# A change to a kernel

A Trainium2 kernel in Tile for eight cores. Each change is traced through the code before it is run; then its result is given, and at the end why.

## The inputs

From the reference program:

~~~python
D_MODEL = 2048
BATCH = 1
SEQ = 256
DEPTH = 2
GRID_W = 64
CTX_LEN = 256
N_MIXERS = 2
MIXER_MLA = 0
MIXER_FOURIER = 1
N_MLA_LAYERS = (DEPTH + 1) // 2
N_FNO_LAYERS = DEPTH // 2
N_HEADS = 16
Q_LORA = 512
KV_LORA = 512
QK_NOPE = 128
QK_ROPE = 64
V_DIM = 128
ROPE_BASE = 10000.0
Q_BLOCK = 128
SM_SCALE = (QK_NOPE + QK_ROPE) ** -0.5
FNO_GROUPS = 8
FNO_GROUP_DIM = D_MODEL // FNO_GROUPS
D_FF = 5632
CONV_W = 3
NORM_EPS = 1e-6
N_MOD = 6
kernel_name = "hybrid_mla_fnet_convffn_dit"
_drawn_inputs = setup_float32
def setup_float32(seed: int = 0) -> dict:
    key = jax.random.key(0)
    ks = jax.random.split(key, 20)
    nrm = jax.random.normal
    f32 = jnp.float32
    D = D_MODEL
    return {
        "x": nrm(ks[0], (BATCH, SEQ, D), f32),
        "c": nrm(ks[1], (BATCH, D), f32),
        "ctx": nrm(ks[2], (BATCH, CTX_LEN, D), f32),
        "c_ctx": nrm(ks[3], (D,), f32),
        "ada_w": nrm(ks[4], (DEPTH, D, N_MOD * D), f32) * D ** -0.5,
        "ada_b": nrm(ks[5], (DEPTH, N_MOD * D), f32) * 0.02,
        "norm1_g": 1.0 + 0.02 * nrm(ks[6], (DEPTH, D), f32),
        "norm2_g": 1.0 + 0.02 * nrm(ks[7], (DEPTH, D), f32),
        "mla_w_dqkv": nrm(ks[8], (N_MLA_LAYERS, D, Q_LORA + KV_LORA + QK_ROPE), f32) * D ** -0.5,
        "mla_q_norm_g": 1.0 + 0.02 * nrm(ks[9], (N_MLA_LAYERS, Q_LORA), f32),
        "mla_kv_norm_g": 1.0 + 0.02 * nrm(ks[10], (N_MLA_LAYERS, KV_LORA), f32),
        "mla_w_uq": nrm(ks[11], (N_MLA_LAYERS, Q_LORA, N_HEADS * (QK_NOPE + QK_ROPE)), f32) * Q_LORA ** -0.5,
        "mla_w_ukv": nrm(ks[12], (N_MLA_LAYERS, KV_LORA, N_HEADS * (QK_NOPE + V_DIM)), f32) * KV_LORA ** -0.5,
        "mla_w_o": nrm(ks[13], (N_MLA_LAYERS, N_HEADS * V_DIM, D), f32) * (N_HEADS * V_DIM) ** -0.5,
        "fno_w": nrm(ks[14], (N_FNO_LAYERS, D, D), f32) * D ** -0.5,
        "ffn_w_up": nrm(ks[15], (DEPTH, D, 2 * D_FF), f32) * D ** -0.5,
        "ffn_conv_w": nrm(ks[16], (DEPTH, CONV_W, 2 * D_FF), f32) * CONV_W ** -0.5,
        "ffn_conv_b": nrm(ks[17], (DEPTH, 2 * D_FF), f32) * 0.02,
        "ffn_w_down": nrm(ks[18], (DEPTH, D_FF, D), f32) * D_FF ** -0.5,
        "final_norm_g": 1.0 + 0.02 * nrm(ks[19], (D,), f32),
    }
def setup_float32(seed=0):
    import zlib
    import numpy as np
    out = dict(_drawn_inputs(seed))
    spreads = {}
    factors = {'norm1_g': 6.941,
     'norm2_g': 2.841,
     'mla_q_norm_g': 8.0,
     'mla_kv_norm_g': 8.0,
     'ffn_conv_b': 3.589,
     'final_norm_g': 2.922}
    for name, (base, spread) in spreads.items():
        noise = np.random.default_rng([zlib.crc32(name.encode()), seed]).standard_normal(out[name].shape)
        drawn = base * np.exp(spread * noise) if base else spread * noise
        out[name] = __import__('jax').numpy.asarray(drawn.astype(out[name].dtype))
    for name, factor in factors.items():
        out[name] = (out[name] * factor).astype(out[name].dtype)
    return out
def setup_inputs():
    return {k: jnp.asarray(v).astype(jnp.bfloat16) for k, v in setup_float32(0).items()}
~~~

## The kernel

This version passes the check below. Parts that the changes do not touch are left out, as marked.

~~~python
import numpy as np
import ml_dtypes
import contextlib
import concourse.bass as bass
import concourse.tile as tile
from concourse import mybir
BF = mybir.dt.bfloat16
F32 = mybir.dt.float32
F16 = mybir.dt.float16
ALU = mybir.AluOpType
ACTF = mybir.ActivationFunctionType
AX = mybir.AxisListType
DEP = mybir.DependencyInfo(mybir.DependencyClass.Sync, mybir.DependencyReason.DATA)
G8 = [list(range(8))]
A8 = ("core_a", "core_b", "hbm")
D = 2048
EPS = 1e-6
DFF = 5632
FF = DFF // 8
SM = 192 ** -0.5
CAP = 1100000
def input_shard_spec():
# ... lines 23 to 35 left out
def _tables():
# ... lines 37 to 58 left out
    C, S = np.cos(th) / 16.0, np.sin(th) / 16.0
# ... lines 60 to 64 left out
class _K:
    def __init__(self, tc, ins, outs):
        self.tc, self.nc, self.ins, self.outs = tc, tc.nc, ins, outs
        self.loads = []
        self.q = []
        self.pending = None
        self.ncoll = 0
    def load(self, out, in_):
        self.q.append((out, in_))
    def mark(self, name):
        self.q.append(name)
    def gate(self, ins, name):
        self.pending = ins
        self.pump(name)
    def pump(self, name):
        while True:
            e = self.q.pop(0)
            if isinstance(e, str):
                assert e == name, (e, name)
                return
            i = self.issue(*e)
            if self.pending is not None:
                self.tc.add_manual_dep(i.ins, self.pending.ins.name, DEP, reason="gate")
                self.pending = None
    def issue(self, out, in_):
# ... lines 90 to 94 left out
        for prev, m in reversed(self.loads):
            tot += m
            if tot > CAP:
                self.tc.add_manual_dep(i.ins, prev.ins.name, DEP, reason="window")
# ... lines 99 to 101 left out
    def coll(self, outs, sems):
        self.ncoll += 1
        return self.tc.collective(replica_groups=G8, shared_outs=outs, sems=sems)
    def run(self):
# ... lines 106 to 111 left out
        with contextlib.ExitStack() as st:
            P = lambda name, bufs=1: st.enter_context(tc.sbuf_pool(name=name, bufs=bufs))
# ... lines 114 to 118 left out
            ET = mybir.EngineType
            with tc.manual_schedule(engines={ET.PE, ET.Activation, ET.DVE, ET.Pool, ET.SP}):
                self.body(early_d, trig_d, late_d)
    def mm(self, shape=(128, 512), dt=F32):
        return self.psp.tile(list(shape), dt, name="mm", tag="mm")
    def sm(self, shape, dt=F32):
        return self.psm.tile(list(shape), dt, name="smt", tag="smt", bufs=2)
    def warm(self, n):
        ps = self.sm([128, 256])
        for _ in range(int(2 * n)):
            self.nc.tensor.matmul(ps[:], self.fill[:, 0:128], self.fill[:], start=True, stop=True)
    def body(self, early_d, trig_d, late_d):
        tc, nc, ins = self.tc, self.nc, self.ins
        cp, wp, tp = self.cp, self.wp, self.tp
        V, A, T, PL = nc.vector, nc.scalar, nc.tensor, nc.gpsimd
        T_ = lambda shape, dt, name, tag=None: cp.tile(list(shape), dt, name=name, tag=tag or name)
# ... lines 135 to 142 left out
        rc_ = T_([32, 128], BF, "rows_c")
        PL.dma_start(out=rc_[0:16, :], in_=ins["c"].rearrange("o (k p) -> (o k) p", p=128))
        PL.dma_start(out=rc_[16:32, :], in_=ins["c_ctx"].rearrange("(k p) -> k p", p=128))
        A.dma_start(out=early[:], in_=early_d[:, :])
        rows = T_([28, 128], BF, "rows")
        rowsB = T_([14, 128], BF, "rowsB")
        PL.dma_start(out=rows[0:4, :], in_=ins["norm1_g"].rearrange("l (t p) -> (l t) p", p=128))
        gpid = PL.partition_id()
        adab = ins["ada_b"].rearrange("l (m f) -> (l m) f", f=2048)
        for t in range(2):
            PL.dma_start(out=rows[4 + 12 * t : 16 + 12 * t, :],
                         in_=adab[:, t * 128 : t * 128 + 1920][:, bass.ds(gpid * 256, 128)])
        self.fill = early
# ... lines 156 to 158 left out
        pls = [wp.tile([128, 8, 192 + 64 * i], F16, name=f"pl{i}", tag=f"dnw{i}", bufs=1) for i in range(2)]
        rc1 = [wp.tile([128, 8, 192 + 64 * i], F16, name=f"rc1{i}", tag="dnw2" if i else "late", bufs=1) for i in range(2)]
        G = {}
        ada = {}
        def load_ada(l, m, halves=None, brk=None):
            if halves:
                hs_ = [wp.tile([128, 8, 256], BF, name="adah", tag=t, bufs=1) for t in halves]
                sl = lambda k: (hs_[k // 8], k % 8)
            else:
                w = wp.tile([128, 16, 256], BF, name="adaw", tag="adaw", bufs=3)
# ... lines 169 to 183 left out
        wdq = wp.tile([128, 2, 1152], BF, name="wdq", tag="wdq", bufs=1)
# ... lines 185 to 188 left out
        wuq = wp.tile([128, 4, 512], BF, name="wuq")
        usrc = ins["mla_w_uq"].rearrange("o (t p) n -> p (o t) n", p=128)
        self.load(wuq[:, :, 0:384], usrc)
        wukv = wp.tile([128, 4, 512], BF, name="wukv", tag="wukv", bufs=1)
# ... lines 193 to 203 left out
        def load_col(w, src):
            for q in range(4):
                self.load(w[:, q * 4 : q * 4 + 4, :], src[:, q * 4 : q * 4 + 4, :])
        load_ada(0, 2)
        wo = wp.tile([128, 16, 256], BF, name="wo", tag="wo", bufs=1)
        wsrc = ins["mla_w_o"].rearrange("o (t p) n -> p (o t) n", p=128)
        load_ada(0, 4)
        for q in range(4):
            self.load(wo[:, q * 4 : q * 4 + 4, :], wsrc[:, q * 4 : q * 4 + 4, :])
        up, dn = {}, {}
        dnt = wp.tile([128, 2048], BF, name="dnt")
        def load_up(l, g, marks={}):
            c0, n, vo = ((0, 256, 256), (256, 448, 512))[g]
            w = wp.tile([128, 16, vo + n], BF, name=f"up{g}", tag=f"up{g}", bufs=1)
# ... lines 218 to 220 left out
            for t in range(2):
                for r0, h in [(r0, h) for r0 in range(0, 8, m) for h in range(2)] if g or not t else [(r0, h) for h in range(2) for r0 in (0, 4)]:
# ... lines 223 to 231 left out
                        else:
                            self.load(wv[:, t, r0 : r0 + m, h * vo : h * vo + n], src)
            up[l, g] = w
        def load_dn(l):
            src = ins["ffn_w_down"][l]
            ws = []
            for jj in range(3):
                w = wp.tile([128, 2 if jj < 2 else 1, 2048], BF, name="dnw", tag=f"dnw{jj}", bufs=1)
# ... lines 240 to 252 left out
        ones32 = T_([128, 128], F32, "ones32")
        PL.memset(ones32[:], 1.0)
        sst = T_([128, 4], F32, "sst")
        xsq = T_([128, 4, 256], BF, "xsq", "pT0")
        ssp = T_([128, 8], BF, "ssp")
        ssx = T_([128, 8, 8], BF, "ssx")
        for i in (2, 3, 0, 1):
            A.activation(xsq[:, i, :], xtok[:, i // 2, i % 2, :], ACTF.Square, accum_out=sst[:, i : i + 1])
        cps = self.sm([128, 32], BF)
        T.transpose(cps[:], rc_[:, :], ident[0:32, 0:32])
        cs = T_([128, 16, 2], F16, "cs")
# ... lines 264 to 268 left out
        with self.coll([ssx[:]], 1) as cc:
            inc = cc.remote_dma_broadcast_einops(ssx[:], ssp[:], remote_sem=cc.sems[0], repeat="R p f -> S p R f")
            PL.dma_start(out=rowsB[4:8, :], in_=ins["mla_q_norm_g"].rearrange("l (t p) -> (l t) p", p=128))
            PL.dma_start(out=rowsB[8:12, :], in_=ins["mla_kv_norm_g"].rearrange("l (t p) -> (l t) p", p=128))
            PL.dma_start(out=rowsB[0:4, :], in_=ins["norm2_g"].rearrange("l (t p) -> (l t) p", p=128))
            PL.dma_start(out=rowsB[12:14, :], in_=ins["final_norm_g"].rearrange("(t p) -> t p", p=128))
            sel = T_([128, 2, 32], BF, "sel")
            PL.dma_start(out=sel[:], in_=self.sel_d[:, bass.ds(gpid * 64, 64)].rearrange("p (s i) -> p s i", s=2))
            cc.wait_inc(cc.sems[0], inc, acquire=[ssx[:]])
        vec = T_([128, 28], F32, "vec")
# ... lines 279 to 287 left out
        def gemv_mm(l, m, both=False):
            w = ada[l, m]
            n = 2 if both else 1
            ps = self.sm([128, 2, 2])
            for t in range(2):
                for k in range(16):
                    T.matmul(ps[:, t, 0:n], w(k, t), cs[:, k, 0:n],
                             start=k == 0, stop=k == 15)
            gps[l, m] = ps
        def gemv_part(l, m, ks):
            w = ada[l, m]
            if ks[0] == 0:
                gps[l, m] = self.sm([128, 2, 2])
            for t in range(2):
                for k in ks:
                    T.matmul(gps[l, m][:, t, 0:1], w(k, t), cs[:, k, 0:1],
                             start=k == 0 and t == 0, stop=k == 15 and t == 1)
        def gemv_add(l, m, both=False, out=None):
            ps = gps[l, m]
            o = out if out is not None else T_([128, 2, 2], F32, f"mod{l}{m}")
            b = adabv[:, l, m, :]
            if both:
                V.tensor_tensor(o[:], ps[:], b.unsqueeze(2).broadcast_to([128, 2, 2]), ALU.add)
            else:
                V.tensor_tensor(o[:, :, 0], ps[:, :, 0], b, ALU.add)
            mods[l, m] = o
            return o
        def gemv(l, m, both=False, out=None):
            gemv_mm(l, m, both)
            return gemv_add(l, m, both, out)
        def gvec(l, m, g, name, both=False, k=float(D) ** 0.5):
            o = mods[l, m]
            r = T_([128, 2, 2], F32, name)
            gs = T_([128, 2], F32, name + "s")
            V.tensor_scalar(gs[:], g, k, None, ALU.mult)
            for t in range(2):
                n = 2 if both else 1
                V.tensor_scalar(r[:, t, 0:n], o[:, t, 0:n], 1.0, gs[:, t : t + 1], ALU.add, ALU.mult)
            return r
        xps_ = []
        for g in (1, 0):
            xp = self.mm([128, 2, 256], BF)
            for s in range(2):
                for t in range(2):
                    T.transpose(xp[:, t, s * 128 : (s + 1) * 128], xtok[:, g, s, t * 128 : (t + 1) * 128], ident)
            xps_.append(xp)
        gps[0, 1] = self.sm([128, 2, 2])
        for q in range(4):
            for t in range(2):
# ... lines 337 to 341 left out
            if q == 2:
                vps = self.mm([128, 28], BF)
                T.transpose(vps[:], rows[:, :], ident[0:28, 0:28])
                V.tensor_copy(vec[:], vps[:])
# ... lines 346 to 353 left out
        with self.coll([r[:] for r in rc1] + [bpr[:]], 3) as cc:
            def wkv(t, c0):
                return wdq[:, t, c0 : c0 + 128]
            def dq(i, k):
                ev = A.copy if i else V.tensor_copy
                pl = pls[i]
                if k == 0:
                    ps = self.mm([128, 2, 256])
                    for j2 in range(2):
                        j = 2 * i + j2
# ... lines 364 to 368 left out
                else:
                    ps = self.mm()
                    c0 = 512 + (2 * i + k - 1) * 128
                    for t in range(2):
# ... lines 373 to 379 left out
            V.tensor_scalar(r1l[:], sstot[:], 1.0 / D, EPS, ALU.mult, ALU.add)
            PL.tensor_copy(wdq[:, :, 1088:1152], wdq[:, :, 1024:1088])
            PL.tensor_tensor(r1t[:], r1l[:], mhalf[:], ALU.pow)
            incs = []
            for k in range(4):
# ... lines 385 to 399 left out
            def send1(i):
                incs.append(cc.remote_dma_broadcast_einops(rc1[i][:], pls[i][:], remote_sem=cc.sems[i],
                                                           rearrange="R p S f -> S p R f"))
# ... lines 403 to 409 left out
            V.tensor_copy(xT[:], xps_[0][:])
            psB = self.sm([128, 14])
            for j in range(4):
                for t in range(2):
# ... lines 414 to 426 left out
            inc0, inc = incs
            psRB = self.mm([128, 160])
            for s in range(2):
                T.matmul(psRB[:], ones32[:], dgr[:, s, 0:5, :], start=s == 0, stop=s == 1)
            rb1 = T_([128, 5, 32], F32, "rb1", "pT0")
            V.tensor_copy(rb1[:], psRB[:].rearrange("p (c i) -> p c i", i=32))
            psE = self.sm([96, 1])
            for s in range(2):
                T.matmul(psE[:], dgr[:, s, 5:8, :], ones32[:, 0:1], start=s == 0, stop=s == 1)
# ... lines 436 to 438 left out
            for h in range(2):
                qrz[h] = T_([128, 256], F16, f"qrz{h}")
                PL.memset(qrz[h][:], 0.0)
            PL.memset(act[64:128, 5, :], 0.0)
            PL.tensor_copy(wuq[:, :, 384:512].rearrange("p j (h f) -> p j h f", h=2),
                           wuq[:, :, 0:384].rearrange("p j (h f) -> p j h f", h=2)[:, :, :, 128:192])
            cvr = T_([8, 1408], BF, "cvr", "S0")
            for (nm, r0, n) in (("ffn_conv_w", 0, 6), ("ffn_conv_b", 6, 2)):
                src = ins[nm]
                src = src.rearrange("l k (h f) -> (l k) h f", h=2) if n == 6 else src.rearrange("l (h f) -> l h f", h=2)
                PL.dma_start(out=cvr[r0 : r0 + n, 0:1280].rearrange("a (h f) -> a h f", h=2),
                             in_=src[:, :, bass.ds(gpid * FF, 640)])
                PL.dma_start(out=cvr[r0 : r0 + n, 1280:1408].rearrange("a (h f) -> a h f", h=2),
                             in_=src[:, :, bass.ds(gpid * FF + 640, 64)])
            cc.wait_inc(cc.sems[0], inc0, acquire=[rc1[0][:]])
            cc.wait_inc(cc.sems[2], incb, acquire=[bpr[:]])
            cc.wait_inc(cc.sems[1], inc, acquire=[rc1[1][:]])
        for i in range(2):
            PL.tensor_tensor(trig[:, i * 256 : (i + 1) * 256].rearrange("p (a b) -> p a b", a=4),
                             trig_c[:, i, 0:4].unsqueeze(2).broadcast_to([128, 4, 64]),
                             trig_c[:, i, 4:68].unsqueeze(1).broadcast_to([128, 4, 64]), ALU.mult)
# ... lines 460 to 466 left out
        late = wp.tile([128, 1536], BF, name="late", tag="late", bufs=1)
        self.load(late[:, 0:512], late_d[:, :])
        fno = wp.tile([128, 16, 256], BF, name="fno", tag="wo", bufs=1)
# ... lines 470 to 479 left out
        rck = wp.tile([128, 8, 320], F16, name="rck", tag="up1", bufs=1)
        with self.coll([rcq[:], rck[:]], 2) as cc:
            vps = self.sm([128, 14], BF)
            T.transpose(vps[:], rowsB[:, :], ident[0:14, 0:14])
            V.tensor_copy(vecB[:], vps[:])
# ... lines 485 to 497 left out
            V.tensor_tensor(brb[:, 384:448].rearrange("p (g i) -> p g i", g=2),
                            bs[:, 12:14].unsqueeze(2).broadcast_to([128, 2, 32]), rb1[:, 3:5, :], ALU.mult)
            psA = [self.mm([128, 192 + 64 * i]) for i in range(2)]
            def rowsum(i):
                for r in range(8):
                    T.matmul(psA[i][:], ident, rc1[i][:, r, :], start=r == 0, stop=False)
            def rowshift(i):
                T.matmul(psA[i][:], ident, brb[:, 192 * i : 448 if i else 192], start=False, stop=True)
                A.activation(csq[:, i * 192 : (i + 1) * 192], psA[i][:, 0:192], ACTF.Square)
            def colgain(i):
                V.tensor_tensor(cg[:, i * 6 : i * 6 + 6, :], psA[i][:, 0:192].rearrange("p (a i) -> p a i", i=32),
                                gg[:, i * 2 : i * 2 + 2, :].rearrange("p j g -> p (j g)").unsqueeze(2).broadcast_to([128, 6, 32]),
                                ALU.mult)
# ... lines 511 to 514 left out
            colgain(0)
            psC = self.sm([96, 1])
            for j in range(4):
                T.matmul(psC[:], csq[:, j * 96 : (j + 1) * 96], ones[:, 0:1], start=j == 0, stop=j == 3)
# ... lines 519 to 523 left out
            A.activation(dum[:, 1:2], dum[:, 2:3], ACTF.Exp)
            psK = self.sm([128, 32])
            T.matmul(psK[:], rotT, krx[:], start=True, stop=True)
            colgain(1)
            V.reciprocal(r2[:], r2l[:])
            dg2 = T_([96, 96], F32, "dg2")
            V.tensor_scalar(dg2[:], ident[0:96, 0:96], r2[:], None, ALU.mult)
            psR = self.mm([128, 96])
            T.matmul(psR[:], ones32[0:96, :], dg2[:], start=True, stop=True)
            V.tensor_tensor(m2k[:, 256:288], psA[1][:, 192:224], rb1[:, 0, :], ALU.mult)
# ... lines 534 to 544 left out
            inck = cc.remote_dma_broadcast_einops(rck[:], m2k[:], remote_sem=cc.sems[1], repeat="R p f -> S p R f")
            PL.memset(dnt[64:128, :], 0.0)
            self.warm(6.5)
            gemv_mm(0, 2)
# ... lines 549 to 552 left out
            qn = {}
            qps = self.mm([128, 256])
            for j in range(4):
                T.matmul(qps[:], wuq[:, j, 384:512], cq(j), start=j == 0, stop=j == 3)
            qr = T_([128, 256], F16, "qr")
            A.activation(qr[:], qps[:], ACTF.Copy, scale=SM)
            def qproj(h):
                ps = self.mm([128, 256])
                for j in range(4):
                    T.matmul(ps[:], wuq[:, j, h * 192 : h * 192 + 128], cq(j), start=j == 0, stop=j == 3)
                qn[h] = T_([128, 256], F16, f"qn{h}")
                A.activation(qn[h][:], ps[:], ACTF.Copy, scale=SM)
            qproj(0)
            rot_ps = self.sm([128, 256])
            T.matmul(rot_ps[:], rotT, qr[:], start=True, stop=True)
            t1 = tp.tile([128, 256], F32, name="t1", tag="a0", bufs=3)
            t2 = tp.tile([128, 256], F32, name="t2", tag="a1", bufs=2)
# ... lines 570 to 578 left out
        def conv_mm():
            cvv = T_([128, 11, 8], F32, "cvv")
            cvp = self.sm([128, 11, 8], BF)
            for ct in range(11):
                o = 1280 if ct == 10 else (ct % 2) * 640 + (ct // 2) * 128
                T.transpose(cvp[:, ct, :], cvr[:, o : o + 128], ident[0:8, 0:8])
            cvp_.append((cvv, cvp))
        def conv_ev():
            cvv, cvp = cvp_[0]
            V.tensor_copy(cvv[:], cvp[:])
            self.cw = lambda l, k, ct: cvv[:, ct, l * 3 + k : l * 3 + k + 1]
            self.cb = lambda l, ct: cvv[:, ct, 6 + l : 7 + l]
            for l in range(2):
                csum[l] = T_([128, 11], F32, f"csum{l}")
                V.tensor_reduce(csum[l][:], cvv[:, :, l * 3 : l * 3 + 3], AX.X, ALU.add)
        csum = {}
        rope = rck[:, :, 256:320]
        ckvc = T_([128, 4, 8, 64], F16, "ckvc", "S1")
        for j in range(4):
            PL.tensor_copy(ckvc[:, j, :, :], rck[:, :, j * 64 : j * 64 + 64])
        ckv = lambda j: rck[:, :, j * 64 : j * 64 + 64]
        kn = {}
        def kproj(h):
            ps = self.mm()
            for j in range(4):
                T.matmul(ps[:], wukv[:, j, h * 256 : h * 256 + 128], ckv(j), start=j == 0, stop=j == 3)
            kn[h] = T_([128, 512], F16, f"kn{h}")
            A.copy(kn[h][:], ps[:])
        kproj(0)
        kproj(1)
        vt = T_([128, 4, 256], BF, "vt", "xtok")
        vr = lambda j: wukv[:, j, :].rearrange("p (h f) -> p h f", h=2)[:, :, 128:256]
        oall = [T_([128, 8, 256], BF, f"oall{h}", f"A{h}") for h in range(2)]
        om = [T_([128, 256], BF, f"om{h}") for h in range(2)]
        blocks = [(h, qt) for h in range(2) for qt in range(2)]
        pTs = [T_([128, 4, 256], BF, f"pTt{h}", f"pT{h}") for h in range(2)]
        pss, nms, ps_, dgs, pts = {}, {}, {}, {}, {}
        def scores(b):
            h, qt = b
            ps = self.mm()
            qs = slice(qt * 128, (qt + 1) * 128)
            T.matmul(ps[:], qn[h][:, qs], kn[h][:], start=True, stop=False)
            T.matmul(ps[:], qrz[h][:, qs], rope, start=False, stop=True)
            pss[b] = ps
        def soft1(b):
            nm = tp.tile([128, 1], F32, name="nm", bufs=4)
            V.tensor_reduce(nm[:], pss[b][:], AX.X, ALU.max, negate=True)
            p = tp.tile([128, 512], BF, name="p", bufs=4)
            su = tp.tile([128, 1], F32, name="su", bufs=4)
            A.activation(p[:], pss[b][:], ACTF.Exp, bias=nm[:], accum_out=su[:])
            ps_[b], nms[b] = p, su
        def soft2(b):
            ri = tp.tile([128, 1], F32, name="ri", bufs=4)
            V.reciprocal(ri[:], nms[b][:])
            dgs[b] = tp.tile([128, 128], BF, name="dg", bufs=4)
            PL.tensor_scalar(dgs[b][:], ident, ri[:], None, ALU.mult)
        def soft3(b):
            pt = self.mm([128, 4, 128])
            for kt in range(4):
                T.matmul(pt[:, kt, :], ps_[b][:, kt * 128 : (kt + 1) * 128], dgs[b][:], start=True, stop=True)
            pts[b] = pt
        def soft4(b):
            h, qt = b
            qs = slice(qt * 128, (qt + 1) * 128)
            (A.copy if qt else V.tensor_copy)(pTs[h][:, :, qs], pts[b][:])
        def vproj(kp):
            ps = self.mm([128, 2, 256])
            for k2 in range(2):
                kt = kp * 2 + k2
                for j in range(4):
                    T.matmul(ps[:, k2, :], ckvc[:, j, 2 * kt : 2 * kt + 2, :], vr(j),
                             start=j == 0, stop=j == 3)
            return ps
        def recv_bufs(l):
            return ([T_([128, 8, 258], BF, f"h2r{l}{t}", f"{'BA'[l]}{t}") for t in range(2)], T_([128, 8, 2], BF, f"ssr{l}"))
        h2bufs = {0: recv_bufs(0)}
        astack = contextlib.ExitStack()
        cc = acc = astack.enter_context(self.coll([o[:] for o in oall] + [r[:] for r in h2bufs[0][0]] + [h2bufs[0][1][:]], 5))
        for i, b in enumerate(blocks):
            scores(b)
            soft1(b)
            if i > 1:
                soft2(blocks[i - 2])
        soft2((1, 0))
        def pv(h):
            ops = self.mm([128, 256])
            for kt in range(4):
                T.matmul(ops[:], vt[:, kt, h * 128 : (h + 1) * 128], pTs[h][:, kt, :], start=kt == 0, stop=kt == 3)
            last = (A.copy if h else V.tensor_copy)(om[h][:], ops[:])
            if h:
                self.gate(last, 'e')
            return cc.remote_dma_broadcast_einops(oall[h][:], om[h][:], remote_sem=cc.sems[h],
                                                  repeat="R p f -> S p R f")
        v0 = vproj(0)
        V.tensor_copy(vt[:, 0:2, :], v0[:])
        soft2((1, 1))
        v1 = vproj(1)
        A.copy(vt[:, 2:4, :], v1[:])
        for b in blocks:
            soft3(b)
            soft4(b)
        pv(0)
        inc = pv(1)
        self.warm(2.5)
        gemv(0, 4)
        G2 = gvec(0, 4, n2g(0), "G2_0")
        gemv(0, 3)
        for h in range(2):
            cc.wait_inc(cc.sems[h], inc, acquire=[oall[h][:]])
        A.activation(dum[:, 3:4], dum[:, 2:3], ACTF.Silu)
        def colproj(w, src, pp, done, mid=None):
            for h in range(2):
                for t in range(2):
                    for r in range(8):
                        T.matmul(pp[t][:], w[:, 2 * r + h, t * 128 : (t + 1) * 128], src[h][:, r, :],
                                 start=h == 0 and r == 0, stop=h == 1 and r == 7)
                    if mid:
                        mid(h, t)
                    if h:
                        done(t)
        cw_ = lambda *a: self.cw(*a)
        cb_ = lambda *a: self.cb(*a)
        def ssq_tok(sq):
            ps = self.sm([128, 2])
            for s in range(2):
                for t in range(2):
                    T.matmul(ps[:, s : s + 1], sq[:, t, s * 128 : (s + 1) * 128], ones[:, 0:1],
                             start=t == 0, stop=t == 1)
            return ps
        def rstd_tok(view, name, root=False):
            tot = T_([128, 2], F32, name + "t")
            V.tensor_reduce(tot[:], view.rearrange("p r s -> p s r"), AX.X, ALU.add)
            r = T_([128, 2], F32, name)
            if root:
                V.reciprocal(r[:], tot[:])
                A.activation(r[:], r[:], ACTF.Sqrt)
                return r
            tote = T_([128, 2], F32, name + "e")
            V.tensor_scalar(tote[:], tot[:], D * EPS, None, ALU.add)
            PL.tensor_tensor(r[:], tote[:], mhalf[:, 0:2], ALU.pow)
            return r
        def ffn(l, proj, g1, res, x, Gm, gate, out, gap1, gap2, gap3, post, late_gate=None, tail=None, stack=None, cc=None):
            pay = [T_([128, 258], BF, f"h2p{l}{t}") for t in range(2)]
            for t in range(2):
                V.memset(pay[t][:, 257:258], 0.0)
            rcv, ssr_ = h2bufs[l]
            rG = T_([128, 2, 256], F32, f"rG{l}", "pT0")
            gG = T_([128, 2, 1], F32, f"gG{l}")
            V.tensor_tensor(gG[:], g1[:, :, 0:1], Gm[:, :, 0:1], ALU.mult)
            for t in range(2):
                V.tensor_scalar(rG[:, t, :], res(t), Gm[:, t, 0:1], None, ALU.mult)
            def shift():
                for t in range(2):
                    V.tensor_copy(pay[t][:, 256:257], mods[l, 3][:, t, 0:1])
            if l == 0:
                shift()
            ssy = T_([128, 2], BF, f"ssy{l}")
            sq = tp.tile([128, 2, 256], BF, name="sqx", tag="sqx")
            with contextlib.ExitStack() as own:
                own, sems = stack, (range(2, 5), range(5, 8))[l]
                pp = [self.mm([128, 256]) for _ in range(2)]
                incs = []
                def done(t):
                    V.scalar_tensor_tensor(pay[t][:, 0:256], pp[t][:], gG[:, t, :], rG[:, t, :], ALU.mult, ALU.add)
                    if l == 1 and t == 0:
                        gemv_part(1, 3, range(12, 16))
                        gemv_add(1, 3)
                        shift()
                    incs.append(cc.remote_dma_broadcast_einops(rcv[t][:], pay[t][:], remote_sem=cc.sems[sems[t]],
                                                               repeat="R p f -> S p R f"))
                    V.scalar_tensor_tensor(x[:, t, :], pp[t][:], g1[:, t, 0:1], res(t), ALU.mult, ALU.add)
                    A.activation(sq[:, t, :], x[:, t, :], ACTF.Square)
                proj(pp, done)
                inc = incs[0]
                self.warm(2)
                ps = ssq_tok(sq)
                self.gate(V.tensor_copy(ssy[:], ps[:]), 'fj'[l])
                inc2 = cc.remote_dma_broadcast_einops(ssr_[:], ssy[:], remote_sem=cc.sems[sems[2]], repeat="R p f -> S p R f")
                for t in range(2):
                    cc.wait_inc(cc.sems[sems[t]], inc, acquire=[rcv[t][:]])
                cc.wait_inc(cc.sems[sems[2]], inc2, acquire=[ssr_[:]])
                own.close()
            for f in gap1:
                f()
            if tail:
                for t in range(2):
                    V.tensor_scalar(xF[:, t, :], x[:, t, :], fg[:, t : t + 1], None, ALU.mult)
            rt = rstd_tok(ssr_[:], f"rf{l}")
            dgf = T_([128, 2, 2, 128], BF, f"dgf{l}", "dgf")
            for s in range(2):
                V.tensor_scalar(dgf[:, 0, s, :], ident, rt[:, s : s + 1], None, ALU.mult)
            for s in range(2):
                V.scalar_tensor_tensor(dgf[:, 1, s, :], ident, rt[:, s : s + 1], dgf[:, 0, s, :], ALU.mult, ALU.subtract)
            sv, ups = {}, {}
            def up_mm(cts, t):
                cts = cts if isinstance(cts, (list, range)) else [cts]
                if t == 0:
                    for ct in cts:
                        ups[ct] = self.mm([128, 257])
                m = (8, 2, 4)[(len(cts) > 1) + (cts[0] == 0 and len(cts) > 1)]
                for r0 in range(0, 8, m):
                    for ct in cts:
                        g, o = (0, (ct % 2) * 256 + (ct // 2) * 128) if ct < 4 else (1, 384 if ct == 10 else (ct % 2) * 512 + (ct // 2 - 2) * 128)
                        for r in range(r0, r0 + m):
                            T.matmul(ups[ct][:], up[l, g][:, 2 * r + t, o : o + 128], rcv[t][:, r, 0:257],
                                     start=t == 0 and r == 0, stop=t == 1 and r == 7)
            up_mm([0, 2, 1, 3], 0)
            up_mm(0, 1)
            rps = self.sm([128, 256])
            for i in range(2):
                T.matmul(rps[:], ones[:], dgf[:, i, :, :].rearrange("p s f -> p (s f)"), start=i == 0, stop=i == 1)
            rb = T_([128, 256], F32, f"rb{l}", "kn1")
            A.copy(rb[:], rps[:])
            st, m0s, a1s = {}, {}, {}
            def conv1(ct):
                ps = ups[ct]
                v = tp.tile([128, 258], F32, name="vt_", bufs=3)
                V.tensor_tensor(v[:, 1:257], ps[:, 0:256], rb[:], ALU.mult)
                V.tensor_scalar(v[:, 0:258:257], ps[:, 256:257].broadcast_to([128, 2]), -1.0, None, ALU.mult)
                bb = tp.tile([128, 1], F32, name="bb", bufs=4)
                V.scalar_tensor_tensor(bb[:], ps[:, 256:257], csum[l][:, ct : ct + 1], cb_(l, ct), ALU.mult, ALU.add)
                a0 = tp.tile([128, 256], F32, name="a0", tag="a0", bufs=3)
                A.activation(a0[:], v[:, 1:257], ACTF.Identity, scale=cw_(l, 1, ct), bias=bb[:])
                if ct < 10:
                    m0s[ct] = tp.tile([128, 256], F32, name="m0", bufs=2)
                    A.activation(m0s[ct][:], v[:, 0:256], ACTF.Copy, scale=cw_(l, 0, ct))
                st[ct] = (v, a0)
            def convp(ct):
                if ct < 10:
                    a1s[ct] = tp.tile([128, 256], F32, name="a1", tag="a1", bufs=2)
                    PL.tensor_tensor(a1s[ct][:], st[ct][1][:], m0s[ct][:], ALU.add)
            def conv2(ct):
                v, a0 = st[ct]
                if ct < 10:
                    a1 = a1s[ct]
                else:
                    a1 = tp.tile([128, 256], F32, name="a1", tag="a1", bufs=2)
                    V.scalar_tensor_tensor(a1[:], v[:, 0:256], cw_(l, 0, ct), a0[:], ALU.mult, ALU.add)
                a2 = tp.tile([128, 256], BF, name="a2", bufs=5)
                V.scalar_tensor_tensor(a2[:], v[:, 2:258], cw_(l, 2, ct), a1[:], ALU.mult, ALU.add)
                sv[ct] = a2
                if ct == 10:
                    sg = tp.tile([64, 256], BF, name="sgt", bufs=1)
                    A.activation(sg[:], a2[64:128, :], ACTF.Silu)
                    sv["g", ct] = sg
                elif ct % 2:
                    sg = tp.tile([128, 256], BF, name="sg", bufs=2)
                    A.activation(sg[:], a2[:], ACTF.Silu)
                    sv["g", ct] = sg
            def conv3(ct):
                if ct == 10:
                    V.tensor_tensor(act[0:64, 5, :], sv[10][0:64, :], sv["g", ct][:], ALU.mult)
                elif ct % 2:
                    V.tensor_tensor(act[:, ct // 2, :], sv[ct - 1][:], sv["g", ct][:], ALU.mult)
            for ct in range(11):
                if ct == 5:
                    PL.tensor_copy(up[l, 1][:, :, 448:512], up[l, 1][:, :, 896:960])
                if ct == 4:
                    up_mm(range(4, 9), 0)
                    up_mm(9, 0)
                    up_mm([4, 5], 1)
                elif ct and ct != 5:
                    up_mm(ct, 1)
                if ct == 9:
                    up_mm(10, 0)
                conv1(ct)
                if ct > 0:
                    convp(ct - 1)
                if ct > 1:
                    conv2(ct - 2)
                if ct > 2:
                    conv3(ct - 3)
            conv2(9)
            conv2(10)
            conv3(9)
            conv3(10)
            yp = T_([128, 8, 256], BF, f"yp{l}0", "S0")
            if l == 0:
                yb = wp.tile([128, 16, 960], BF, name="yrb", tag="up1", bufs=1)
                yb = yb[:].rearrange("p a b -> p (a b)")
                yr, yr1 = (yb[:, i * 2048 : i * 2048 + 2048] for i in range(2))
                yr = yr.rearrange("p (r f) -> p r f", r=8)
                yr1 = yr1.rearrange("p (u r f) -> p u r f", u=2, r=8)
            else:
                yr = T_([128, 8, 256], BF, f"yr{l}0", "B0")[:]
                yr1 = T_([128, 2, 8, 128], BF, f"yr{l}1", "B1")[:]
            yp1 = T_([128, 2, 8, 128], BF, f"yp{l}1", "S1")
            parts = [(yp[:], yr)] + [(yp1[:, u, :, :], yr1[:, u, :, :]) for u in range(2)]
            Wd = dn[l]
            sums = {}
            SL = ((0, slice(0, 256)), (1, slice(0, 128)), (1, slice(128, 256)))
            def ysum_mm(i, s=None):
                sl = SL[i][1]
                cs_ = slice(s * 128, s * 128 + 128) if s is not None else slice(0, sl.stop - sl.start)
                ps = self.mm([128, cs_.stop - cs_.start])
                for r in range(8):
                    T.matmul(ps[:], ident, parts[i][1][:, r, cs_], start=r == 0, stop=r == 7)
                sums[i, s] = (SL[i][0], cs_ if s is not None else sl, ps)
            def ysum_ev(i, s=None):
                t, sl, ps = sums[i, s]
                V.scalar_tensor_tensor(out[:, t, sl], ps[:], gate[:, t, 0:1], x[:, t, sl], ALU.mult, ALU.add)
                post(t, sl)
            def ysum(i, s=None):
                ysum_mm(i, s)
                ysum_ev(i, s)
            with contextlib.ExitStack() as ystack:
                if tail:
                    cc = ystack.enter_context(self.coll([p[1] for p in parts] + tail.outs, 9))
                else:
                    cc = ystack.enter_context(self.coll([p[1] for p in parts] + late_outs(), 9))
                    self.fcc, self.fstack = cc, ystack.pop_all()
                dps, incs = {}, []
                def send(i):
                    incs.append(cc.remote_dma_broadcast_einops(parts[i][1], parts[i][0], remote_sem=cc.sems[i],
                                                               rearrange="R p S f -> S p R f"))
                def down_mm(t, s2, js):
                    if js[0] == 0:
                        dps[s2] = self.mm([128, 2, 256])
                    ps = dps[s2]
                    for q in range(2):
                        f0 = (s2 * 2 + q) * 256 + t * 128
                        for j in js:
                            T.matmul(ps[:, q, :], Wd[j][:, f0 : f0 + 128], act[:, j, :],
                                     start=j == 0 and q == 0, stop=j == 5 and q == 1)
                for js in ((0, 1, 2), (3,)):
                    for s2 in range(4):
                        down_mm(0, s2, js)
                if tail:
                    A.activation(dum[:, 1:2], dum[:, 2:3], ACTF.Sqrt)
                for s2 in range(4):
                    down_mm(0, s2, (4, 5))
                    (V.tensor_copy if s2 % 2 else A.copy)(yp[:, s2 * 2 : s2 * 2 + 2, :], dps[s2][:])
                send(0)
                for u in range(2):
                    if u:
                        cc.wait_inc(cc.sems[0], incs[0], acquire=[parts[0][1]])
                        y00 = T_([128, 128], F32, f"y00{l}", "y00")
                        V.tensor_reduce(y00[:], parts[0][1][:, :, 0:128].rearrange("p r f -> p f r"), AX.X, ALU.add)
                        sums[0, 0] = (0, slice(0, 128), y00)
                    for i, (q0, n) in enumerate(((0, 4), (4, 2), (6, 2)) if u else ((0, 4), (4, 4))):
                        ps = self.mm([128, n, 128])
                        for q in range(n):
                            f0 = (q0 + q) * 256 + 128
                            for j in range(6):
                                T.matmul(ps[:, q, :], Wd[j][:, f0 : f0 + 128], act[:, j, u * 128 : (u + 1) * 128],
                                         start=j == 0, stop=j == 5)
                        last = (A.copy if i == 1 or u else V.tensor_copy)(yp1[:, u, q0 : q0 + n, :], ps[:])
                    send(1 + u)
                    if l == 0 and u == 0:
                        lv = late[:, 0:1024].rearrange("p (t k b) -> p t k b", t=2, b=2)
                        PL.tensor_copy(lv[:, 1, :, 0], lv[:, 0, :, 0])
                        PL.tensor_scalar(lv[:, 1, :, 1], lv[:, 0, :, 1], -1.0, None, ALU.mult)
                    elif l == 0:
                        PL.tensor_scalar(late[:, 1024:1536].rearrange("p (t n) -> p t n", t=2),
                                         late[:, 0:1024].rearrange("p (t n) -> p t n", t=2)[:, :, 256:512], -1.0, None, ALU.mult)
                if l == 0:
                    self.gate(last, 'g')
                if tail:
                    late_gate()
                    ysum_ev(0, 0)
                    tail.gf()
                    cc.wait_inc(cc.sems[1], incs[1], acquire=[parts[1][1]])
                    ysum_mm(1)
                    ysum_ev(1)
                    tail.xg(sums[1, None])
                    ysum_mm(0, 1)
                    tail.xg(sums[0, 0])
                    tail.prep(1)
                    tail.ssq(cc, 0)
                    tail.send(cc, 1)
                    tail.prep(0)
                    tail.send(cc, 0)
                    cc.wait_inc(cc.sems[2], incs[2], acquire=[parts[2][1]])
                    ysum_mm(2)
                    tail.xg(sums[0, 1])
                    ysum_ev(0, 1)
                    tail.prep(2)
                    tail.send(cc, 2)
                    ysum_ev(2)
                    tail.xg(sums[2, None])
                    tail.rt1(cc, 0)
                    tail.rt2(0)
                    tps = tail.tr(3)
                    ps = tail.ssq_mm(1)
                    tail.ssq_ev(cc, 1, ps)
                    tail.ev3(tps)
                    tail.send(cc, 3)
                    tail.finish(cc)
                    return
                late_gate()
                ysum_ev(0, 0)
                ysum(0, 1)
                for f in gap2:
                    f()
                cc.wait_inc(cc.sems[1], incs[1], acquire=[parts[1][1]])
                ysum(1)
                for f in gap3:
                    f()
                cc.wait_inc(cc.sems[2], incs[2], acquire=[parts[2][1]])
            ysum(2)
        x1 = T_([128, 2, 256], F32, "x1")
        x2 = T_([128, 2, 256], F32, "x2")
        sspay = T_([128, 2], BF, "sspay")
        ssr = T_([128, 8, 2], BF, "ssr")
        fall = []
        def late_outs():
            fall.extend(T_([128, 8, 256], BF, f"fall{t}", f"B{t}") for t in range(2))
            h2bufs[1] = recv_bufs(1)
            return [ssr[:]] + [f[:] for f in fall] + [r[:] for r in h2bufs[1][0]] + [h2bufs[1][1][:]]
        def mod1(m, g=None):
            def f():
                gemv(1, m)
                if g is not None:
                    G[m] = gvec(1, m, g, f"G{m}b")
            return f
        gemv5 = T_([128, 2, 2], F32, "mod05")
        hf = T_([128, 2, 256], BF, "hf", "dgf")
        shf = T_([128, 2], BF, "shf")
        sqf = tp.tile([128, 2, 256], BF, name="sqx", tag="sqx")
        def hf_ev(t):
            return V.tensor_scalar(hf[:, t, :], x2[:, t, :], G[1][:, t, 0:1], None, ALU.mult)
        def post0(t, sl):
            A.activation(sqf[:, t, sl], x2[:, t, sl], ACTF.Square)
        ffn(0, lambda *a: colproj(wo, oall, *a), mods[0, 2], lambda t: xT[:, t, :], x1, G2, gemv5, x2,
            [lambda: (conv_mm(), conv_ev())], [mod1(1, n1g(1)), lambda: hf_ev(0)], [], post0, lambda: gemv(0, 5, out=gemv5), None, astack, acc)
        self.gate(hf_ev(1), 'h')
        fcc, fstack = self.fcc, self.fstack
        cc = fcc
        A.activation(dum[:, 1:2], dum[:, 2:3], ACTF.Sqrt)
        self.warm(2.5)
        ps = ssq_tok(sqf)
        V.tensor_scalar(sspay[:], ps[:], D * EPS / 8, None, ALU.add)
        inc = cc.remote_dma_broadcast_einops(ssr[:], sspay[:], remote_sem=cc.sems[8], repeat="R p f -> S p R f")
        cc.wait_inc(cc.sems[8], inc, acquire=[ssr[:]])
        csd = late[:, 0:1024].rearrange("p (t n) -> p t n", t=2)
        nsn = late[:, 1024:1536].rearrange("p (t n) -> p t n", t=2)
        dps = []
        for s in range(2):
            ps = self.mm()
            for t in range(2):
                T.matmul(ps[:], hf[:, t, s * 128 : (s + 1) * 128], csd[:, t, :], start=t == 0, stop=t == 1)
            dps.append(ps)
        gemv_mm(1, 0)
        rtf = rstd_tok(ssr[:], "rtf", True)
        tv2 = lambda ap, t: ap.rearrange("p (c n) -> p c n", c=2)[:, :, t * 128 : (t + 1) * 128]
        abt = [T_([128, 2, 2, 128], BF, f"ab{t}", ("hs", "xtok")[t]) for t in range(2)]
        for t in range(2):
            V.tensor_scalar(abt[t][:, 1, :, :], tv2(dps[1][:], t), rtf[:, 1:2], None, ALU.mult)
            A.activation(abt[t][:, 0, :, :], tv2(dps[0][:], t), ACTF.Copy, scale=rtf[:, 0:1])
        gemv_add(1, 0)
        V.tensor_scalar(shf[:], mods[1, 0][:, :, 0], 16.0, None, ALU.mult)
        fm = [T_([128, 256], BF, f"fm{t}") for t in range(2)]
        for t in range(2):
            ps = self.mm([128, 256])
            for s in range(2):
                T.matmul(ps[:], abt[t][:, s, 0, :], csd[:, s, 0:256], start=s == 0, stop=False)
# ... lines 1035 to 1057 left out
        sqe = tp.tile([128, 2, 256], BF, name="sqx", tag="sqx")
        gF = T_([128, 2], F32, "gF")
        xF = T_([128, 2, 256], F32, "xF", "pT1")
        def tail_prep():
            gemv(1, 5, out=mod15)
        def post1(t, sl):
            A.activation(sqe[:, t, sl], x4[:, t, sl], ACTF.Square)
        fsp = [T_([128, 2], BF, f"fsp{s}") for s in range(2)]
        fsr = [T_([128, 8, 2], BF, f"fsr{s}") for s in range(2)]
        PC = ((0, 0), (0, 1), (1, 0), (1, 1))
        fp = [T_([128, 128], BF, f"fpay{i}", (None, "om0", "om1", "fm0")[i]) for i in range(4)]
        frA = wp.tile([128, 2, 8, 128], BF, name="frA", tag="wo", bufs=1)
        fr = [frA[:, 0, :, :], frA[:, 1, :, :]]
        fr += [wp.tile([128, 8, 128], BF, name=f"frcv{t}", tag=t, bufs=1)[:] for t in ("late", "wuq")]
# ... lines 1072 to 1075 left out
        class Tail:
            outs = [f[:] for f in fsr] + fr
            def xg(_, e):
                t, sl, ps = e
                V.scalar_tensor_tensor(xg[:, t, sl], ps[:], gF[:, t : t + 1], xF[:, t, sl], ALU.mult, ALU.add)
            def gf(_):
                V.tensor_tensor(gF[:], mod15[:, :, 0], fg[:], ALU.mult)
            def tr(_, i):
                s, t = PC[i]
                tps = self.mm([128, 128], BF)
                T.transpose(tps[:], xg[:, t, s * 128 : s * 128 + 128], ident)
                return tps
            def prep(self_, i):
                A.copy(fp[i][:], self_.tr(i)[:])
            def ev3(_, tps):
                V.tensor_copy(fp[3][:], tps[:])
            def send(_, cc, i):
                fin[i] = cc.remote_dma_broadcast_einops(fr[i], fp[i][:], remote_sem=cc.sems[3 + i], repeat="R p f -> S p R f")
            def ssq_mm(_, s):
                ps = self.sm([128, 1])
                for t in range(2):
                    T.matmul(ps[:], sqe[:, t, s * 128 : (s + 1) * 128], ones[:, 0:1], start=t == 0, stop=t == 1)
                return ps
            def ssq_ev(_, cc, s, ps):
                V.tensor_scalar(fsp[s][:, 0:1], ps[:], D * EPS / 8, None, ALU.add)
                fin[4 + s] = cc.remote_dma_broadcast_einops(fsr[s][:], fsp[s][:], remote_sem=cc.sems[7 + s], repeat="R p f -> S p R f")
            def ssq(self_, cc, s):
                self_.ssq_ev(cc, s, self_.ssq_mm(s))
            def rt1(_, cc, s):
                cc.wait_inc(cc.sems[7 + s], fin[4 + s], acquire=[fsr[s][:]])
                self.tot = T_([128, 1], F32, f"rtlt{s}")
                V.tensor_reduce(self.tot[:], fsr[s][:], AX.XY, ALU.add)
            def rt2(_, s):
                rts[s] = T_([128, 1], F32, f"rtl{s}")
                V.reciprocal(rts[s][:], self.tot[:])
                A.activation(rts[s][:], rts[s][:], ACTF.Sqrt)
            def finish(self_, cc):
                ots = [[T_([128, 4, 256], BF, f"ot{s}{c}", f"{'SA'[c]}{s}") for c in range(2)] for s in range(2)]
                def scale(i, c, act=False):
                    s, t = PC[i]
                    o, f = ots[s][c][:, :, t * 128 : t * 128 + 128], fr[i][:, 4 * c : 4 * c + 4, :]
                    if act:
                        A.activation(o, f, ACTF.Copy, scale=rts[s][:])
                    else:
                        V.tensor_scalar(o, f, rts[s][:], None, ALU.mult)
                def store(s, c):
                    (A if s and c else nc.sync).dma_start(out=od[:, s, 4 * c : 4 * c + 4, :], in_=ots[s][c][:])
                def wait(i):
                    cc.wait_inc(cc.sems[3 + i], fin[i], acquire=[fr[i]])
# ... lines 1125 to 1141 left out
        def shift_part(h, t):
            if (h, t) in ((0, 1), (1, 0)):
                gemv_part(1, 3, range(8, 12) if h else range(8))
        ffn(1, lambda *a: colproj(fno, fall, *a, shift_part), mods[1, 2], lambda t: x2[:, t, :], x3, G[4], mod15, x4,
            [], [], [], post1, tail_prep, Tail(), fstack, fcc)
def kernel(tc: tile.TileContext, ins: dict, outs: list) -> None:
    _K(tc, ins, outs).run()
~~~

## The check

Each version is built for the chip and then run in the instruction-level simulator with its race detector on. The run must end, and the outputs must be finite and agree with the reference within bounds. A version can fail by a data race, a semaphore race, a deadlock, NaN or inf, wrong values, a read of memory that it has not written, or a refusal by the build. The simulator fills memory that was never written with NaN and refuses most reads of bytes that still belong to an earlier tile. Tile gives a tile its slot at its first write; tiles of one tag take their slots in the order in which the code first writes them, while other ready work may be reordered; a deadlock over slots is found when the kernel is built.

## Change 1, to the kernel above

~~~diff
--- before.py
+++ after.py
@@ -774,7 +774,7 @@
                 cts = cts if isinstance(cts, (list, range)) else [cts]
                 if t == 0:
                     for ct in cts:
-                        ups[ct] = self.mm([128, 257])
+                        ups[ct] = (self.sm if ct == 10 else self.mm)([128, 257])
                 m = (8, 2, 4)[(len(cts) > 1) + (cts[0] == 0 and len(cts) > 1)]
                 for r0 in range(0, 8, m):
                     for ct in cts:
@@ -836,11 +836,10 @@
                 if ct == 4:
                     up_mm(range(4, 9), 0)
                     up_mm(9, 0)
+                    up_mm(10, 0)
                     up_mm([4, 5], 1)
                 elif ct and ct != 5:
                     up_mm(ct, 1)
-                if ct == 9:
-                    up_mm(10, 0)
                 conv1(ct)
                 if ct > 0:
                     convp(ct - 1)
~~~

### Trace

1. The diff, hunk by hunk.
   - Hunk 1: in `up_mm`, the accumulator of `ct == 10`, shape `[128, 257]` F32, comes from `self.sm` (tag `smt`, `bufs=2`) instead of `self.mm` (tag `mm`).
   - Hunk 2a: `up_mm(10, 0)` is added at `ct == 4`, after `up_mm(9, 0)` and before `up_mm([4, 5], 1)`. It reads `up[l, 1]` and `rcv[0]`.
   - Hunk 2b: the call `if ct == 9: up_mm(10, 0)` is removed.

2. Hunk 1, space. `[128, 257]` F32 is 1028 bytes per partition. The largest `smt` tile printed is `[128, 256]` F32, 1024 bytes. The Trainium skill's PSUM page gives a bank as 2 KiB, 512 fp32 values, so 257 columns are legal for one matmul output in one bank. This closes.

3. Hunk 1, slots. Does the accumulator, held from `ct == 4` to `ct == 10`, starve `smt`?
   - Before the loop in `ffn(0)`, `smt` tiles are `ps` of `ssq_tok` (read into `ssy`), `cvp` (read by `V.tensor_copy(cvv[:], cvp[:])`) and `rps` (read by `A.copy(rb[:], rps[:])`). All three readers are issued before `ct == 4`.
   - Inside the loop there is no other `self.sm`. `conv1(10)` is the last reader, and the later `gemv(0, 5, ...)` and `gemv(1, 1)` come after it.
   - In `ffn(1)`, `gps[1, 3]` is read by `gemv_add(1, 3)` inside `done(0)`, before the loop.
   So a free slot exists, and one more remains beside it.

4. Hunk 1, the `mm` side. At `ct == 4` tiles 4, 5, 6, 7, 8 and 9 are first written, as before. Tiles 0 to 3 have readers `conv1(0)` to `conv1(3)`, already issued. Tile 10 no longer asks for a seventh, so `mm` demand falls. The number of `mm` slots is in left-out `run`, but the change only lowers demand here. No cycle appears.

5. Hunk 1, accumulation. Tile 10 receives `start=t == 0 and r == 0` at `ct == 4`, and its second half with `stop=t == 1 and r == 7` at `ct == 10`. Does another group's start clear its bits in between? The bits belong to the bank, and two live tiles do not share a bank, while the groups for 4 to 9 sit in `mm`. This closes.

6. Hunk 2a, operands. For `up_mm(10, 0)`: `cts = [10]`, so `m = (8, 2, 4)[0] = 8`; `g, o = (1, 384)`. The stationary operand is `up[l, 1][:, 2 * r, 384:512]` for r = 0 (row 0), r = 3 (row 6), r = 7 (row 14). The moving operand `rcv[0][:, r, 0:257]` has been acquired by `cc.wait_inc`, with column 256 from the shift and column 257 unused.

7. Who writes columns 384:512 of `up[l, 1]`? In `load_up`, g = 1 gives `c0, n, vo = 256, 448, 512`, so the tile is `[128, 16, 960]`. The printed load writes `h * vo : h * vo + n`: columns 0:448 for h = 0 and 512:960 for h = 1. Columns 448:512 are in neither range. Some load lines are left out.
   The printed writer is `PL.tensor_copy(up[l, 1][:, :, 448:512], up[l, 1][:, :, 896:960])`, under `if ct == 5`. It puts the last 64 gate columns beside the last 64 value columns, which `conv2` later needs at `a2[64:128, :]`.

8. Order of that copy against the moved read.
   - Before: `ct == 5` issues the copy, `ct == 9` issues the first read; the tracker sees write then read.
   - After: `ct == 4` issues the matmuls, `ct == 5` the copy. The tracked relation is now a read followed by a write, so the copy waits for the matmuls. Nothing makes the matmuls wait for the copy. The order is fixed by the code, not by luck.
   The `t == 1` half at `ct == 10` still follows the copy and is sound.

9. What do the bytes hold in `ffn(0)`? One row is 960 * 2 = 1920 bytes, so columns 448:512 of row 0 are slot bytes 896 to 1023. The earlier tile of tag `up1` is `rck`, `[128, 8, 320]` F16, 5120 bytes, covering that range. The new tile has not written them, so they still belong to `rck`. Row 6 starts at byte 11520, beyond `rck`: on the printed lines these bytes have no writer and would be NaN.
   The first matmul, r = 0, already touches `rck`'s bytes, so the refused read precedes any NaN reaching `ups[10]`.

10. Hunk 2b: the removed call carried no wait or semaphore. `conv1(9)` and its neighbours lose nothing.

11. Weighing. Slots, banks and accumulation close. The one fault is certain on every schedule: layer 0's first `up_mm(10, 0)` reads columns 448:512 before the copy at `ct == 5` fills them. The forecast is a refused read of bytes not yet written in this tile, with NaN in partitions 64 to 127 of tile 10 as the less likely first sign.

Verdict before the run: it reads memory that it has not written, or goes out of bounds (chance of passing: 3 in 100).

### Result

The version read memory that it had not written, or went out of bounds.

~~~text
concourse.bass_interp.WorkerFailure: Worker process crashed during simulation: 1 (exit code 1), 2 (exit code 1), 3 (exit code 1), 4 (exit code 1), 5 (exit code 1), 6 (exit code 1), 7 (exit code 1), 8 (exit code 1)
Worker 1 raised RuntimeError: Attempt to read data for sbuf tensor up1_435 (id: 61) accessed memory that's potentially conflicting with
- rck_456 (line 480, id: 82)
(The other workers' errors are in this exception's `raised`, and on stderr.)
~~~

## Trying a fix

Step 9 found this fault: `up1_435` is `up[0, 1]`, and layer 0's early `up_mm(10, 0)` reads unwritten bytes that still belong to `rck_456`. A repair must put the printed copy under `if ct == 5` ahead of that read, keeping the read early.

~~~diff
--- before.py
+++ after.py
@@ -832,5 +832,5 @@
                     V.tensor_tensor(act[:, ct // 2, :], sv[ct - 1][:], sv["g", ct][:], ALU.mult)
             for ct in range(11):
-                if ct == 5:
+                if ct == 4:
                     PL.tensor_copy(up[l, 1][:, :, 448:512], up[l, 1][:, :, 896:960])
                 if ct == 4:
~~~

The copy now precedes every read of columns 448:512, in both layers, so the matmuls of tile 10 wait for it. It makes Pool wait earlier for the loads of `up[l, 1]`, ahead of `convp(3)`; those loads need nothing from `convp(3)`, so no cycle is seen. The space is unchanged. The remaining risk is the `smt` accumulator, whose slot demand looks closed, and whatever the left-out load lines hide. Chance of passing: 90 in 100.

The patched version passed the check.

The run confirms that the copy at `ct == 4`, ahead of `up_mm(10, 0)`, cures the fault in the simulator; the patched version was not run on a chip. The early read stays. Given up is some overlap: the early half reads even rows, yet also waits for the copy of the odd ones. That the loads need nothing from `convp(3)` leaned partly on left-out lines. By the code, running `up_mm(10, 0)` after the copy at `ct == 5` would also mend it (not run).

## Why change 1 failed

Most reads, through a new tile, of bytes that it takes over from an earlier one are refused until the new tile has written them, and the tracker orders accesses as the code gives them. The first part is the stated check. In the passing kernel `up_mm(10, 0)` came at `ct == 9`, behind the copy. By the code a chip would be harmed (not run): leftover bytes would serve as weights for output partitions 64 to 127.

The trace in hindsight. The forecast was right. Steps 7 to 9 decided it, by the cause the message reports.

Step 3 is false in its list of `smt` tiles: `ffn(0)` makes four before the loop, since `self.warm(2)` takes one as well, which nothing reads; the three readers and the slot conclusion stand, and the patched version passed with the accumulator in `smt`.

Step 4 is false in "no longer asks for a seventh": the base wrote tile 10 at `ct == 9`, when only tile 9 was still unread, so it was the second live tile; `mm` demand still does not rise.

Step 7 relied on printed load lines with some left out. The failing run settles that a gap within `rck`'s bytes, row 0's or row 2's, was unwritten when read. It does not settle the NaN named for the later rows, because that run stopped first.

To carry over. When a matmul over a weight tile is moved earlier, check whether all columns it reads come from the load, or some from an on-chip copy whose trip in the loop must still precede it.
